# A change to a kernel

A Trainium2 kernel in raw Bass. Each change is traced through the code before it is run; then its result is given, and at the end why.

## The inputs

From the reference program:

~~~python
D_MODEL = 1024
BATCH = 1
SEQ = 512
DEPTH = 1
CHUNK = 64
N_MEM = 256
HEAD_DIM = 64
D_MIX = D_MODEL
FOX_HEADS = D_MIX // 2 // HEAD_DIM
CHK_HEADS = D_MIX // 2 // HEAD_DIM
D_FOX = FOX_HEADS * HEAD_DIM
D_CHK = CHK_HEADS * HEAD_DIM
LEFT_CHUNKS = 8
BAND = (LEFT_CHUNKS + 1) * CHUNK
MAX_REL = 128
N_REL = 2 * MAX_REL + 1
Q_BLOCK = 128
MEM_HEADS = 4
MEM_HEAD_DIM = D_MODEL // MEM_HEADS
D_FF = 4 * D_MODEL
EPS = 1e-6
D_IN = 3 * D_FOX + FOX_HEADS + 3 * D_CHK
D_MIX_2 = D_MODEL
ATT_HEADS = 8
ATT_KV_HEADS = 2
ATT_HEAD_DIM = 64
WINDOW = 128
ATT_BLOCK = 128
GLA_HEADS = 4
GLA_DK = 64
GLA_DV = 128
GLA_GATE_RANK = 16
GLA_TAU = 16.0
GLA_CHUNK = 64
PEER_HEADS = 8
PEER_QDIM = 256
N_KEYS = 128
N_EXPERTS = N_KEYS * N_KEYS
PEER_TOPK = 16
PEER_BLOCK = 128
NORM_EPS = 1e-6
ATT_Q_W = ATT_HEADS * ATT_HEAD_DIM
ATT_KV_W = ATT_KV_HEADS * ATT_HEAD_DIM
GLA_QK_W = GLA_HEADS * GLA_DK
GLA_V_W = GLA_HEADS * GLA_DV
IN_WIDTH = sum(IN_SIZES)
_drawn_inputs = setup_inputs
def setup_inputs(seed=0):
    out = dict(first_inputs(seed))
    for name, value in second_inputs(seed + 1).items():
        if name != "x":
            out[name + "_2"] = value
    return out
def setup_inputs(seed=0):
    import zlib
    import numpy as np
    out = dict(_drawn_inputs(seed))
    spreads = {}
    factors = {'b_ada_2': 6.126,
     'norm1_w_2': 8.0,
     'attn_sinks_2': 8.0,
     'gla_gate_bias_2': 8.0,
     'gla_norm_w_2': 8.0,
     'norm2_w_2': 8.0,
     'peer_wq_2': 7.655,
     'peer_subkeys_2': 7.643,
     'peer_u_2': 8.0,
     'peer_v_2': 7.606,
     'final_norm_w_2': 2.736}
    for name, (base, spread) in spreads.items():
        noise = np.random.default_rng([zlib.crc32(name.encode()), seed]).standard_normal(out[name].shape)
        drawn = base * np.exp(spread * noise) if base else spread * noise
        out[name] = __import__('jax').numpy.asarray(drawn.astype(out[name].dtype))
    for name, factor in factors.items():
        out[name] = (out[name] * factor).astype(out[name].dtype)
    return out
~~~

## The kernel

This version passes the check below. Parts that the changes do not touch are left out, as marked.

~~~python
from contextlib import ExitStack
import numpy as np
import concourse.bass as bass
from concourse import mybir
F32 = mybir.dt.float32
F32R = mybir.dt.float32r
BF16 = mybir.dt.bfloat16
U32 = mybir.dt.uint32
ALU = mybir.AluOpType
ACT = mybir.ActivationFunctionType
AX = mybir.AxisListType
P = 128
TOK = 512
NB = TOK // P
D = 1024
KT = D // P
COLS = 512
# ... lines 18 to 25 left out
MEM = 256
# ... lines 27 to 37 left out
TOPK = 16
SLOTS = PEER_HEADS * TOPK
N_KEYS = 128
CAND_PARTS = [(0, 1, 16), (1, 1, 8), (2, 2, 5), (4, 4, 3), (8, 8, 1)]
CAND = sum(na * nb for _, na, nb in CAND_PARTS)
assert all(any(a0 <= a < a0 + na and TOPK // (a + 1) <= nb for a0, na, nb in CAND_PARTS) for a in range(TOPK))
RING = 8
TURNS = SLOTS // RING
QUARTERS = 4
CHUNKS = 2 * QUARTERS
SHARED = range(1, RING, 2)
W_SLOTS = 3
C_IN, C_OUT, C_MK, C_MV, C_MQ, C_MO, C_FF1, C_FF2, C_IN2, C_OUT2, C_END = (
    0, 12, 16, 20, 24, 28, 32, 40, 64, 74, 76)
G_IN, G_OUT, G_MK, G_MV, G_MQ, G_MO, G_FF1, G_FF2, G_IN2, G_OUT2 = (
    0, 24, 32, 40, 44, 52, 60, 76, 108, 130)
# ... lines 54 to 60 stand in the diff
    return G_OUT2 + LATE.index(event)
(N_MIX, N_Y, N_MEM, N_MEMPRE, N_MEMY, N_FF, N_ATT2, N_PEER) = range(8)
NORMED = [N_MEMPRE, N_FF, N_ATT2, N_PEER]
SCALED = [N_MIX, N_Y, N_MEMPRE, N_MEMY, N_FF, N_ATT2]
STATS = {N_MIX: 0, N_Y: 4, N_MEM: 12, N_MEMPRE: 14, N_FF: 18, N_ATT2: 22, N_PEER: 26}
BLOCKS = {N_MIX: 0, N_Y: 4, N_MEM: 8, N_MEMPRE: 10, N_FF: 14, N_ATT2: 18, N_PEER: 22}
# ... lines 67 to 74 left out
        return "mem", (u - U_MEM) // NB, u % NB, MEM
    return "swa", (u - U_SWA) // NB, u % NB, (P if u % NB == 0 else 2 * P)
def build(nc, A, out):
    ctx = ExitStack()
    with ctx:
        def sb(name, shape, dt=F32):
# ... lines 81 to 86 stand in the diff
        def below(*shapes):
            with ExitStack() as inner:
                return [inner.enter_context(nc.sbuf_tensor(name, shape, dt)) for name, shape, dt in shapes]
        HTH, = below(("h_T_high", [P, KT, TOK], F32R))
        HT = sb("h_T", [P, KT, TOK])
        HTL, = below(("h_T_low", [P, KT, TOK], F32R))
        GATE = sb("gate_rows", [P, 2, D])
        levelmask = sb("level_masks", [P, 8, P])
        FINROW = sb("final_gain_row", [P, D])
        WS, = below(("weights_split", [P, W_SLOTS, KT * COLS], F32R))
        W = sb("weights", [P, W_SLOTS, KT * COLS])
        _, WFL, WFH = below(("mixer_parts", [P, 14848], F32), ("w_forget_low", [P, KT * 72], F32R),
                            ("w_forget_high", [P, KT * 72], F32R))
        FHH, FHL = below(("hidden_high", [P, FF_T, TOK], F32R), ("hidden_low", [P, FF_T, TOK], F32R))
        AREA = sb("area", [P, 16384])
        SCR = sb("scratch", [P, 4096])
        GROW = sb("gain_row", [P, D])
        NWROW = sb("gla_norm_row", [P, COLS])
        ident = sb("ident", [P, P])
# ... lines 106 to 129 left out
        def area(lo, n, **dims):
            v = AREA[:, lo:lo + n]
            return v.rearrange("p (a b) -> p a b", **dims) if dims else v
        fqT, fkT, cqT, ckT = (area(2048 * i, 2048, b=TOK) for i in range(4))
        wf = area(14848, KT * 72)
        fv, cv = area(8192, 2048, b=COLS), area(10240, 2048, b=COLS)
# ... lines 136 to 139 left out
        relb = area(13824, 2048, b=COLS)
        MX, memT = area(0, 2048, b=D), area(2048, 2048, b=MEM)
        mkT, mv, mqT = area(4096, 2048, b=MEM), area(6144, 2048, b=D), area(8192, 4096, b=TOK)
        aqT, akT, av = area(0, 2048, b=TOK), area(2048, 512), area(2560, 512, b=P)
        gqT, gkT = area(3072, 1024, b=TOK), area(4096, 1024, b=TOK)
        gv, gg = area(5120, 2048, b=COLS), area(7168, 2048, b=COLS)
        decay = area(9216, 1024, b=TOK)
        attd = area(10240, 2048, b=COLS)
        atto = area(12288, 3072, b=COLS)
# ... lines 149 to 154 stand in the diff
                               for lo, n in ((0, 2048), (2048, 1024), (3072, 1024)))
        score_bank = [bank[i] for i in (0, 1, 2, 7)]
        ada = SCR[:, 0:3072].rearrange("p (a b) -> p a b", b=D)
        crow = SCR[:, 3072:4096]
        diag = SCR[:, 0:2048].rearrange("p (a b) -> p a b", b=D)
        fade = SCR[:, 0:2048].rearrange("p (a j t) -> p a j t", a=2, j=2)
        masked = SCR[:, 2048:4096].rearrange("p (a b) -> p a b", b=COLS)
        gq2 = HT[:, 0:4, :].rearrange("p (a j) t -> p a j t", a=2)
        gk2 = HT[:, 4:8, :].rearrange("p (a j) t -> p a j t", a=2)
        def scr(lo, n, dt=None, **dims):
            v = SCR[:, lo:lo + n]
            v = v.bitcast(dt) if dt else v
            return v.rearrange("p (a b) -> p a b", **dims) if dims else v
        topv, topi = scr(0, 256, b=TOPK), scr(256, 256, U32, b=TOPK)
        topf, bestv = scr(512, 64, b=TOPK), scr(576, 128, b=TOPK)
# ... lines 170 to 182 stand in the diff
        row1_landed, row2_landed, row3_landed, mem_landed, sub_landed = map(sem, ("row1_landed", "row2_landed", "row3_landed", "mem_landed", "sub_landed"))
        w_landed = [sem(f"w_landed{i}") for i in range(W_SLOTS)]
        ada_landed = [sem(f"ada_landed{i}") for i in range(3)]
        rel_landed = [sem(f"rel_landed{i}") for i in range(4)]
        row_landed = [sem(f"row_landed{i}") for i in range(RING)]
        out_landed = sem("out_landed")
        w_used, ada_used, masks_ready, c_ready = map(sem, ("w_used", "ada_used", "masks_ready", "c_ready"))
        w_split_v, w_split, f_split, ident_ready, level_ready = map(sem, ("w_split_v", "w_split", "f_split", "ident_ready", "level_ready"))
        rstd_ready = sem("rstd_ready")
        scaled, squared, ff_added = map(sem, ("scaled", "squared", "ff_added"))
        ss_ready, xn_ready, tp_done, ht_ready = map(sem, ("ss_ready", "xn_ready", "tp_done", "ht_ready"))
        proj_done, proj_out = sem("proj_done"), sem("proj_out")
        post_ready, x_ready = sem("post_ready"), sem("x_ready")
        f_done, f_log = map(sem, ("f_done", "f_log"))
        diag_ready, gate_done, gate_ready = map(sem, ("diag_ready", "gate_done", "gate_ready"))
        head_ready, sc_done, mx_ready, p_ready = map(sem, ("head_ready", "sc_done", "mx_ready", "p_ready"))
        pt_done, pt_ready, pv_done, y_done = map(sem, ("pt_done", "pt_ready", "pv_done", "y_done"))
        z_done, z_log, decay_ready = map(sem, ("z_done", "z_log", "decay_ready"))
        fade_in, fade_out, gq_ready, gk_ready = map(sem, ("fade_in", "fade_out", "gq_ready", "gk_ready"))
# ... lines 202 to 211 stand in the diff
        act_step, dve_step, pool_step = sem("act_step"), sem("dve_step"), sem("pool_step")
        block = ctx.enter_context(nc.Block())
        chunks = [A["w_in"][i] for i in range(12)]
        for name in ("w_out", "w_mk", "w_mv", "w_mq", "w_mo"):
            chunks += [A[name][i] for i in range(4)]
        for r in range(2):
# ... lines 218 to 237 left out
        def _(sp):
            for b in range(NB):
                sp.dma_start(X[:, b, :], A["x"][b]).then_inc(x_landed[b], 16)
# ... lines 241 to 248 left out
            for c in range(C_END):
                if c >= W_SLOTS:
                    sp.wait_ge(*used(c - W_SLOTS))
                width = chunks[c].shape[-1]
                sp.dma_start(W[:, c % W_SLOTS, 0:width], chunks[c]).then_inc(w_landed[c % W_SLOTS], 16)
# ... lines 254 to 264 left out
                if c == C_OUT + 2:
                    for h in range(HEADS):
# ... lines 267 to 270 left out
                        sp.dma_start(relb[:, h % 4, :], bass.AP(A["rel"].tensor, h * REL_W, [[1, P], [1, TOK]])).then_inc(rel_landed[h % 4], 16)
# ... lines 272 to 279 left out
            sp.wait_ge(proj_done, G_OUT2)
            sp.dma_start(subT, A["subkeys"]).then_inc(sub_landed, 16)
# ... lines 282 to 284 left out
            sp.dma_start(wq[:, 0, :], A["w_pq"][0]).then_inc(wq_landed, 16)
            sp.wait_ge(go_ready, NB)
            for i in range(1, 4):
                sp.dma_start(wq[:, i, :], A["w_pq"][i]).then_inc(wq_landed, 16)
            for b in range(NB):
                sp.wait_ge(fin_ready, b + 1)
                sp.dma_start(out[b], XN[:, b, :]).then_inc(out_landed, 16)
            sp.wait_ge(out_landed, 16 * NB)
        @block.gpsimd
        def _(pool):
            steps = [0]
            def link(ins):
                steps[0] += 1
                ins.then_inc(pool_step, 1)
                pool.wait_ge(pool_step, steps[0])
# ... lines 300 to 306 left out
            pool.affine_select(ident[:], ident[:], [[-1, P]], ALU.not_equal, 1.0, 0, 1).then_inc(ident_ready, 1)
# ... lines 308 to 329 left out
            pool.wait_ge(proj_done, G_OUT2)
# ... lines 331 to 340 left out
            def keys(l):
# ... lines 342 to 344 left out
                pool.tensor_tensor(gk2[:, l % 2], gkT, fade[:, l % 2], ALU.mult).then_inc(gk_ready, 1)
# ... lines 346 to 348 left out
            for l in range(7):
                for b in range(NB):
# ... lines 351 to 354 left out
                    pool.tensor_tensor(attd[:, b, :], attd[:, b, :], masked[:, n % 4, :], ALU.add).then_inc(ga_added, 1)
# ... lines 356 to 359 left out
            for b in range(NB):
                for table in range(2):
                    src = A["peer_v"] if table else A["peer_u"]
                    for r in range(SLOTS):
                        k, turn = r % RING, TURNS * (2 * b + table) + r // RING
                        if table == 0 and r % (SLOTS // QUARTERS) == 0:
                            pool.wait_ge(expert_ready, QUARTERS * b + r // (SLOTS // QUARTERS) + 1)
                        if turn == 0 and k % 4 == 0:
                            pool.wait_ge(proj_done, late("out", NB - 1, k // 4) + 1)
                        pool.wait_ge(slot_free[k], turn + 1)
                        index = bass.IndirectOffsetOnAxis(ap=expert[:, b % 2, r:r + 1], axis=0)
                        pool.indirect_dma_start(ring[k], None, src, index).then_inc(row_landed[k], 16)
        @block.scalar
        def _(act):
            steps = [0]
            def link(ins):
                steps[0] += 1
                ins.then_inc(act_step, 1)
                act.wait_ge(act_step, steps[0])
            def root(i, width):
                act.activation(ssq[:, i:i + 1], ssq[:, i:i + 1], ACT.Sqrt, scale=1.0 / width, bias=epsc[:]).then_inc(ss_ready, 1)
            def normed(n, b):
                i = STATS[n] + b
                act.wait_ge(rstd_ready, NB * NORMED.index(n) + b + 1)
                act.activation(XN[:, b, :], X[:, b, :], ACT.Copy, scale=rstd[:, i:i + 1]).then_inc(xn_ready, 1)
# ... lines 385 to 405 left out
            def evac(g, dst, rows=P, width=COLS, scale=1.0, lo=0):
                act.wait_ge(proj_done, g + 1)
                src = bank[g % 4][0:rows, lo:lo + width]
                act.activation(dst, src, ACT.Copy, scale=scale).then_inc(proj_out, 1)
            def evac_post(s, first, following):
                for half in range(2):
                    for b in range(NB):
                        g = first + NB * half + b
                        to, t = XN[:, b, half * COLS:(half + 1) * COLS], psq[:, s, b, half:half + 1]
                        if s == 2:
                            act.wait_ge(ff_added, NB * half + b + 1)
                            act.activation(bank[NB * half + b][:], to, ACT.Square, accum_out=t).then_inc(proj_out, 1)
                        else:
                            src = bank[g % 4][:]
                            act.wait_ge(proj_done, g + 1)
                            link(act.copy(to, src))
                            act.activation(src, src, ACT.Square, accum_out=t).then_inc(proj_out, 1)
                        if half == 1:
                            act.wait_ge(proj_out, g + 1)
                            link(act.activation(t, t, ACT.Identity, bias=psq[:, s, b, 0:1]))
                            act.activation(t, t, ACT.Sqrt, scale=1.0 / D, bias=epsc[:]).then_inc(post_ready, 1)
# ... lines 427 to 435 left out
            def attention(lo, hi):
                for u in range(lo, hi + 4):
# ... lines 438 to 444 left out
                    if u < hi:
                        kind, h, b, n = unit(u)
# ... lines 447 to 452 left out
                        act.activation(prob[:, u % 4, 0:n], src, ACT.Exp, bias=nmax[:, u:u + 1],
                                       accum_out=rsum[:, u:u + 1]).then_inc(p_ready, 1)
# ... lines 455 to 481 left out
            for b in range(NB):
                for half in range(2):
                    i = STATS[N_Y] + 2 * b + half
                    link(act.activation(HT[:, 2 * b + half, :], XN[:, b, half * COLS:(half + 1) * COLS], ACT.Square,
                                        accum_out=ssq[:, i:i + 1]))
                    root(i, D // 2)
            act.wait_ge(mem_landed, 16)
            for b in range(MB):
                i = STATS[N_MEM] + b
                link(act.activation(AREA[:, 2048 + D * b:2048 + D * (b + 1)], MX[:, b, :], ACT.Square,
                                    accum_out=ssq[:, i:i + 1]))
# ... lines 493 to 495 left out
            for k in range(KT):
                act.wait_ge(tp_done, KT * N_MEM + k + 1)
                act.activation(memT[:, k, :], bank[4 + k % 4][:, 0:MEM], ACT.Copy,
                               scale=gcol[:, GC_MEMKV, k:k + 1]).then_inc(ht_ready, 1)
# ... lines 500 to 516 left out
            for r in range(2):
                for j in range(FF_T):
                    g = G_FF1 + G_ROUND * r + j
                    act.wait_ge(proj_done, g + 1)
                    link(act.activation(bank[g % 4][:], bank[g % 4][:], ACT.Relu))
                    act.activation(bank[g % 4][:], bank[g % 4][:], ACT.Square).then_inc(squared, 1)
                if r == 0:
                    for i in range(2 * NB):
                        act.wait_ge(proj_done, G_FF2 + i + 1)
                        act.copy(XN[:, i % NB, (i // NB) * COLS:(i // NB + 1) * COLS], bank[i][:]).then_inc(proj_out, 1)
# ... lines 527 to 547 left out
            for b in range(NB):
                act.wait_ge(proj_done, g + 18 + b + 1)
                act.activation(gg[:, b, :], bank[(g + 18 + b) % 4][:], ACT.Silu).then_inc(proj_out, 1)
            for i in range(4):
                act.wait_ge(gate_done, i + 1)
                act.copy(GATE[:, i // 2, (i % 2) * COLS:(i % 2 + 1) * COLS], bank[4 + i][:]).then_inc(gate_ready, 1)
            attention(U_SWA, U_END)
            for l in range(len(GLA_HALVES)):
                act.wait_ge(fade_in, l + 1)
                act.activation(fade[:, l % 2], fade[:, l % 2], ACT.Exp, scale=-1.0 / GLA_TAU).then_inc(fade_out, 1)
# ... lines 558 to 562 left out
            for b in range(NB):
                act.wait_ge(go_done, b + 1)
                act.activation(masked[:, b, :], bank[4 + b][:], ACT.Square).then_inc(go_sq, 1)
                act.wait_ge(go_ss, b + 1)
                act.activation(ssy[:, b, :], ssy[:, b, :], ACT.Sqrt, scale=1.0 / GLA_DV, bias=epsc[:]).then_inc(go_rms, 1)
            def evac_late(kind, b):
                for i in range(16 if kind == "query" else 2):
                    g = late(kind, b, i)
# ... lines 571 to 582 stand in the diff
                            k = 4 * i + j
                            ins = act.activation(HT[:, k, b * P:(b + 1) * P], bank[g % 4][:, j * P:(j + 1) * P], ACT.Identity,
                                                 scale=scol[:, 1, k:k + 1], bias=mod[:, 24 + k:25 + k])
                        ins.then_inc(proj_out, 1)
# ... lines 587 to 593 stand in the diff
            def gelus(b):
                act.wait_ge(hid_ready, b + 1)
                act.activation(hid, hid, ACT.Gelu).then_inc(hid_gelu, 1)
            def final_squares(b):
                act.wait_ge(fin_x, b + 1)
                i = 30 + b
                link(act.activation(XN[:, b, :], X[:, b, :], ACT.Square, accum_out=ssq[:, i:i + 1]))
                act.activation(ssq[:, i:i + 1], ssq[:, i:i + 1], ACT.Sqrt, scale=1.0 / D, bias=epsc[:]).then_inc(fin_rms, 1)
            for kind, b in (("mixed", 0), ("mixed", 1), ("out", 0), ("mixed", 2), ("mixed", 3)):
                evac_late(kind, b)
            squares(N_PEER, 0)
            normed(N_PEER, 0)
            evac_late("out", 1)
            evac_late("turn", 0)
# ... lines 608 to 614 stand in the diff
            evac_queries(1)
            exponentials(0)
            for b in range(NB):
                gelus(b)
                act.wait_ge(wgt_ready, b + 1)
                base = TURNS * (2 * b + 1)
                with act.Fori(0, TURNS) as it:
                    for i, k in enumerate(SHARED):
                        act.wait_ge(slot_free[k], it + (base + 1))
                        act.activation(wdiag[:, i, :], ident[:], ACT.Copy,
                                       scale=wgt[:, bass.ds(it * RING + k, 1)]).then_inc(wdiag_ready, 1)
# ... lines 626 to 635 left out
        def _(pe):
# ... lines 637 to 644 left out
            def begin(g, at=None):
                if g >= 4:
                    pe.wait_ge(proj_out, g - 3)
                return bank[g % 4 if at is None else at]
# ... lines 649 to 658 left out
            def tile_T(c, g, x, lo, m, width, wait=None):
                w, ps = arrived(c), begin(g)
                for k in range(KT):
                    if wait is not None:
# ... lines 663 to 665 left out
                ins.then_inc(proj_done, 1)
            def tiles_T(c, g, x, n, width, wait=None):
                for j in range(n):
                    tile_T(c + j // 2, g + j, x, j % 2 * P, P, width, wait if j == 0 else None)
            def tiles_tok(c, g, x, blocks, by_block=False):
                order = [(half, b) for half in range(2) for b in range(blocks)]
                for half, b in sorted(order, key=lambda hb: hb[1]) if by_block else order:
                    w = arrived(c + half)
                    ps = begin(g + b) if half == 0 else bank[(g + b) % 4]
# ... lines 675 to 677 left out
                    if half == 1:
                        ins.then_inc(proj_done, 1)
# ... lines 680 to 687 left out
            def attention(lo, hi):
                def scores(u):
                    kind, h, b, n = unit(u)
                    ps = score_bank[u % 4][:, 0:n]
# ... lines 692 to 712 left out
                def turn(u):
                    n = unit(u)[3]
                    pe.wait_ge(p_ready, u + 1)
                    if u - 2 >= lo:
                        pe.wait_ge(pt_ready, u - 1)
                    for j in range(n // P):
                        ins = pe.transpose(bank[3 + u % 2][:, j * P:(j + 1) * P], prob[:, u % 4, j * P:(j + 1) * P], ident[:])
                    ins.then_inc(pt_done, 1)
                def mix(u):
                    kind, h, b, n = unit(u)
# ... lines 723 to 758 left out
            pe.wait_ge(proj_out, G_OUT)
# ... lines 760 to 772 left out
            for j in range(8):
                w, ps = plain_half(C_MK + j // 2), begin(G_MK + j)[:, 0:MEM]
# ... lines 775 to 779 left out
                ins.then_inc(proj_done, 1)
            for i in range(4):
                w, half = plain_half(C_MV + i), i % 2
                for b in range(MB):
                    g = G_MV + MB * (i // 2) + b
                    ps = begin(g) if half == 0 else bank[g % 4]
# ... lines 786 to 788 left out
                    if half == 1:
                        ins.then_inc(proj_done, 1)
# ... lines 791 to 795 left out
            pe.wait_ge(proj_out, G_MO)
# ... lines 797 to 804 left out
            for r in range(2):
                tiles_T(C_FF1 + C_ROUND * r, G_FF1 + G_ROUND * r, h, FF_T, TOK, wait=None if r else KT * N_FF)
                first = G_FF2 + G_ROUND * r
                pe.wait_ge(proj_out, first)
                for n in range(2):
# ... lines 810 to 812 left out
                    for i, b in order:
# ... lines 814 to 821 left out
                        if i == 3:
                            ins.then_inc(proj_done, 1)
# ... lines 824 to 830 left out
            for b in range(NB):
                w, ps = arrived(c + 2), begin(g + 5 + b)
# ... lines 833 to 835 left out
                ins.then_inc(proj_done, 1)
            tiles_T(c + 3, g + 9, h, 4, TOK)
            tile_T(c + 5, g + 13, h, 0, GLA_RANK, TOK)
            pe.wait_ge(proj_out, g + 14)
# ... lines 840 to 843 left out
            pe.wait_ge(proj_out, G_OUT2)
# ... lines 845 to 851 left out
            def pair(k, q, ki, qi, h):
# ... lines 853 to 869 left out
            for i, (ki, qi) in enumerate([(0, 1), (2, 3), (0, 2), (0, 3), (1, 2), (1, 3)]):
# ... lines 871 to 877 left out
                for h in range(GLA_HEADS):
                    k, q = pair(gk2[:, (l - 1) % 2], gq2[:, (l - 1) % 2], ki, qi, h)
# ... lines 880 to 884 left out
            for b in range(NB):
                for h in range(GLA_HEADS):
                    for j in range(b + 1):
                        a = attd[:, b, :] if j == b else atto[:, pairs[j, b], :]
                        at = 2 * (h % 2) + h // 2
# ... lines 890 to 905 stand in the diff
                    for i, k in enumerate(SHARED):
                        pe.wait_ge(wdiag_ready, n * len(SHARED) + (len(SHARED) * TURNS * b + i + 1))
                        pe.wait_ge(row_landed[k], n * 16 + 16 * (base + 1))
                        for half in range(2):
                            ins = pe.matmul(bank[half][:], wdiag[:, i, :], ring[k][:, half * COLS:(half + 1) * COLS],
                                            start=(first and i == 0), stop=(last and i == len(SHARED) - 1))
# ... lines 912 to 919 stand in the diff
                g = late(kind, b, i)
                if (kind, b, i) == ("turn", 2, 0):
                    pe.wait_ge(proj_out, g)
                    add_rows(0)
                    pe.wait_ge(fin_x, 1)
                if kind == "mixed":
                    pe.wait_ge(go_ready, b + 1)
                    ps = begin(g)
                    for j in range(4):
                        ins = pe.transpose(ps[:, j * P:(j + 1) * P], XN[:, b, (4 * i + j) * P:(4 * i + j + 1) * P], ident[:])
                    ins.then_inc(proj_done, 1)
                elif kind == "out":
                    pe.wait_ge(proj_out, late("mixed", b, 1) + 1)
                    plain_tok(C_OUT2 + i, HT, b, begin(g)[:]).then_inc(proj_done, 1)
                elif kind == "turn":
                    pe.wait_ge(xn_ready, BLOCKS[N_PEER] + b + 1)
                    ps = begin(g)
# ... lines 937 to 943 stand in the diff
                    for k in range(KT):
# ... lines 945 to 962 stand in the diff
            def link(ins):
                steps[0] += 1
                ins.then_inc(dve_step, 1)
                dve.wait_ge(dve_step, steps[0])
            def reciprocal_root(n, b):
# ... lines 968 to 970 left out
            def normed(n):
                for b in range(NB):
# ... lines 973 to 975 left out
                    dve.tensor_scalar(XN[:, b, :], X[:, b, :], rstd[:, i:i + 1], None, ALU.mult).then_inc(xn_ready, 1)
# ... lines 977 to 994 left out
            def add_rounds(n, b):
                to = XN[:, b, n * COLS:(n + 1) * COLS]
                dve.wait_ge(proj_done, G_FF2 + G_ROUND + NB * n + b + 1)
                dve.tensor_tensor(to, to, bank[NB * n + b][:], ALU.add).then_inc(ff_added, 1)
            def add_post(s, landed, value, following):
                dve.wait_ge(landed, value)
                for b in range(NB):
# ... lines 1002 to 1007 left out
                    dve.tensor_tensor(X[:, b, :], X[:, b, :], XN[:, b, :], ALU.add).then_inc(x_ready, 1)
# ... lines 1009 to 1011 left out
            def head_decays(h):
                dve.tensor_scalar(cposh[h % 2][0:72, :], cpos[0:72, :], headsel[0:72, h:h + 1], None, ALU.mult)
                dve.tensor_scalar(cnegh[h % 2][0:72, :], cneg[0:72, :], headsel[0:72, h:h + 1], None, ALU.mult).then_inc(head_ready, 1)
            def attention(lo, hi):
                for u in range(lo, hi + 4):
                    if u < hi:
                        kind, h, b, n = unit(u)
                        dve.wait_ge(sc_done, u + 1)
                        src, mx = score_bank[u % 4][:, 0:n], nmax[:, u:u + 1]
                        if kind == "chk":
# ... lines 1022 to 1026 left out
                            link(dve.tensor_tensor_reduce(out=biased[:, u % 2, 0:n], in0=src, in1=relb[:, h % 4, n - 1::-1],
                                                          scale=1.0, scalar=-3e38, op0=ALU.add, op1=ALU.max, accum_out=mx))
                            dve.tensor_scalar(mx, mx, -1.0, None, ALU.mult).then_inc(mx_ready, 1)
                        elif kind == "swa":
                            link(dve.tensor_reduce(mx, src, AX.X, ALU.max))
                            dve.tensor_scalar(mx, mx, sinks[:, h:h + 1], -1.0, ALU.max, ALU.mult).then_inc(mx_ready, 1)
                        else:
                            dve.tensor_reduce(mx, src, AX.X, ALU.max, negate=True).then_inc(mx_ready, 1)
# ... lines 1035 to 1037 left out
                    if v >= lo:
                        kind, h, b, n = unit(v)
# ... lines 1040 to 1046 left out
                        dve.tensor_scalar(XN[:, b, at:at + w], bank[5 + v % 2][:, 0:w], rinv[:, v:v + 1], None,
                                          ALU.mult).then_inc(y_done, 1)
# ... lines 1049 to 1051 left out
            for r in range(48):
                dve.wait_ge(ada_landed[r % 3], 16 * (r // 3 + 1))
                dve.tensor_tensor_reduce(out=ada[:, r % 3, :], in0=ada[:, r % 3, :], in1=crow, scale=1.0, scalar=0.0,
                                         op0=ALU.mult, op1=ALU.add, accum_out=mod[:, r:r + 1]).then_inc(ada_used, 1)
# ... lines 1056 to 1090 left out
            for b in range(MB):
# ... lines 1092 to 1094 left out
                dve.tensor_scalar(MX[:, b, :], MX[:, b, :], rstd[:, i:i + 1], None, ALU.mult).then_inc(xn_ready, 1)
# ... lines 1096 to 1104 left out
            for i in range(2 * C_ROUND):
                r, j = i // C_ROUND, i % C_ROUND
                if j < FF_T // 2:
                    for t in (2 * j, 2 * j + 1):
# ... lines 1109 to 1111 left out
                        dve.tensor_tensor(FHL[:, t, :], src, FHH[:, t, :].bitcast(F32), ALU.subtract).then_inc(proj_out, 1)
# ... lines 1113 to 1123 left out
            for j in range(2):
                dve.tensor_tensor_scan(fade[:, 0, j, :], fade[:, 1, 0, :], decay[:, j, :], 0.0, ALU.mult, ALU.add).then_inc(decay_ready, 1)
# ... lines 1126 to 1133 left out
            for b in range(NB):
                dve.wait_ge(proj_out, G_IN2 + 18 + b + 1)
                dve.tensor_tensor(gg[:, b, :], gg[:, b, :], NWROW[:], ALU.mult).then_inc(gg_ready, 1)
            attention(U_SWA, U_END)
            def fading(l):
# ... lines 1139 to 1146 left out
                dve.scalar_tensor_tensor(out=f, in0=f, scalar=-1.0, in1=f, op0=ALU.mult, op1=ALU.max).then_inc(fade_in, 1)
            def queries(l):
# ... lines 1149 to 1151 left out
                dve.tensor_tensor(gq2[:, l % 2], gqT, fade[:, l % 2], ALU.mult).then_inc(gq_ready, 1)
# ... lines 1153 to 1155 left out
            for n in range(8 * NB):
# ... lines 1157 to 1168 left out
                for r in range(2):
                    half = slice(2 * P * r, 2 * P * (r + 1))
# ... lines 1171 to 1174 left out
            for b in range(NB):
                dve.wait_ge(go_sq, b + 1)
                dve.tensor_reduce(ssy[:, b, :], masked[:, b, :].rearrange("p (h e) -> p h e", h=GLA_HEADS), AX.X, ALU.add).then_inc(go_ss, 1)
# ... lines 1178 to 1184 left out
            def add_mixed(b):
                dve.wait_ge(proj_out, late("out", b, 1) + 1)
                link(dve.tensor_tensor(XN[:, b, :], XN[:, b, :], GATE[:, 0, :], ALU.mult))
                dve.tensor_tensor(X[:, b, :], X[:, b, :], XN[:, b, :], ALU.add).then_inc(x_ready, 1)
# ... lines 1189 to 1191 left out
            def best_half(vals, pos, src, rest, n):
                for i in range(n):
                    ins = dve.max(vals[:, i, 0:8], src(i))
                link(ins)
                for i in range(n):
                    dve.max_index(pos[:, i, 0:8], vals[:, i, 0:8], src(i))
                    ins = dve.match_replace(rest[:, i, :], vals[:, i, 0:8], src(i), -3e38)
                return ins
# ... lines 1200 to 1206 left out
            def sums(dst, first, second):
                off = 0
                for a0, na, nb in CAND_PARTS:
                    for h in range(2) if na > 1 else (slice(0, 2),):
                        if na > 1:
                            shape = [P, na, nb]
                            to = dst[:, h, off:off + na * nb].rearrange("p (a b) -> p a b", b=nb)
                            ins = dve.tensor_tensor(to, first[:, h, a0:a0 + na, None].broadcast_to(shape),
                                                    second[:, h, None, 0:nb].broadcast_to(shape), ALU.add)
                        else:
                            ins = dve.tensor_tensor(dst[:, :, off:off + nb], second[:, :, 0:nb],
                                                    first[:, :, a0:a0 + 1].broadcast_to([P, 2, nb]), ALU.add)
                    off += na * nb
                return ins
            halves_v = topv.rearrange("p (h s) k -> p s h k", s=2)
            halves_i = topf.rearrange("p (h s) k -> p s h k", s=2)
            def pick(b, q, step):
# ... lines 1224 to 1230 stand in the diff
                elif step == 2:
                    sums(cand, halves_v[:, 0, hs], halves_v[:, 1, hs])
                    link(dve.tensor_copy(topf, topi[:, ls, :]))
                    link(dve.tensor_scalar(halves_i[:, 0], halves_i[:, 0], float(N_KEYS), None, ALU.mult))
                    link(sums(cande, halves_i[:, 0], halves_i[:, 1]))
                    link(best_half(bestv[:, hs, :], bestp, lambda i: cand[:, i, :], candl, 2))
                    link(other_half(bestv[:, hs, :], bestp, candl, 2))
                    link(dve.tensor_copy(bestf, bestp))
                else:
# ... lines 1240 to 1244 left out
                    for i in range(2):
                        ins = dve.tensor_tensor(onehot[i], onehot[i], cande[:, i, None, :].broadcast_to(shape), ALU.mult)
                    link(ins)
                    for i in range(2):
                        ins = dve.tensor_reduce(eid[:, i, :], onehot[i], AX.X, ALU.add)
                    link(ins)
                    dve.tensor_copy(expert[:, b % 2, 2 * TOPK * q:2 * TOPK * (q + 1)].rearrange("p (h k) -> p h k", k=TOPK),
                                    eid).then_inc(expert_ready, 1)
# ... lines 1253 to 1267 stand in the diff
                link(dve.reciprocal(ginv, gsum))
# ... lines 1269 to 1296 stand in the diff
                link(dve.reciprocal(rstd[:, 30 + b:31 + b], ssq[:, 30 + b:31 + b]))
                dve.scalar_tensor_tensor(out=XN[:, b, :], in0=X[:, b, :], scalar=rstd[:, 30 + b:31 + b], in1=FINROW[:],
                                         op0=ALU.mult, op1=ALU.mult).then_inc(fin_ready, 1)
            dve.wait_ge(claimed, 1)
            for k in range(RING):
                dve.sem_inc(slot_free[k], 1)
# ... lines 1303 to 1309 stand in the diff
                            if i < 4 * (QUARTERS - 1):
                                pick(0, i // 4 + 1, i % 4)
                    if c == CHUNKS - 1:
                        prepare(b)
                    hidden(b, c)
                    if b == 1 and c in (1, 2):
# ... lines 1316 to 1332 stand in the diff
    k, n = w.shape
    return w.reshape(k // D, KT, P, n // cols, cols).transpose(3, 0, 2, 1, 4).reshape(-1, P, KT * cols)
def column(v, width=P):
    return v.reshape(-1, width).T
def layouts(i):
# ... lines 1338 to 1340 left out
    a["x"] = i["x"][0].reshape(NB, P, D)
    a["mem"] = i["mem"][0].reshape(MB, P, D).transpose(1, 0, 2)
# ... lines 1343 to 1345 left out
    f = np.zeros((D, 72), np.float32)
# ... lines 1347 to 1389 left out
~~~

## The check

Each version is built for the chip and then run in the instruction-level simulator with its race detector on. The run must end, and the outputs must be finite and agree with the reference within bounds. A version can fail by a data race, a semaphore race, a deadlock, NaN or inf, wrong values, a read of memory that it has not written, or a refusal by the build. The simulator fills memory that was never written with NaN and refuses most reads of bytes that still belong to an earlier tile.

## Change 1, to the kernel above

~~~diff
--- before.py
+++ after.py
@@ -54,7 +54,7 @@
 C_ROUND, G_ROUND = 16, FF_T + 2 * NB
 LATE = [(kind, b, i) for kind, b in (("mixed", 0), ("mixed", 1), ("out", 0), ("mixed", 2), ("mixed", 3), ("out", 1)) for i in range(2)]
 for _b in range(NB):
-    LATE += [("turn", _b, i) for i in range(2)] + [("query", _b, i) for i in range(16)] + [("token", _b, i) for i in range(2)]
+    LATE += [("turn", _b, i) for i in range(2)] + [("query", _b, i) for i in range(16)]
     if _b == 0:
         LATE += [("out", b, i) for i in range(2) for b in (2, 3)]
 def late(*event):
@@ -81,6 +81,8 @@
             return ctx.enter_context(nc.sbuf_tensor(name, shape, dt))
         def sem(name):
             return ctx.enter_context(nc.semaphore(name))
+        with ExitStack() as inner:
+            pair = [inner.enter_context(nc.psum_tensor(f"bank_pair{i}", [P, D], F32)) for i in range(4)]
         bank = [ctx.enter_context(nc.psum_tensor(f"bank{i}", [P, COLS], F32)) for i in range(8)]
         X = sb("x_res", [P, NB, D])
         XN = sb("x_norm", [P, NB, D])
@@ -149,6 +151,9 @@
         glrT = AREA[0:GLA_RANK, 15360:15872]
         wq = area(0, 16384, b=KT * COLS)
         pqT = W[:, 1, 0:2048].rearrange("p (a b) -> p a b", b=P)
+        pqT3 = area(0, 1024, b=P)
+        def query_T(b, i):
+            return pqT3[:, i - 8, :] if b == NB - 1 and i >= 8 else pqT[:, i, :]
         subT = W[:, 1, 2048:4096].rearrange("p (a b) -> p a b", b=N_KEYS)
         left = NWROW[:].rearrange("p (a b) -> p a b", b=N_KEYS)
         prob, probT, biased = (SCR[:, lo:lo + n].rearrange("p (a b) -> p a b", b=COLS)
@@ -170,13 +175,13 @@
         bestp, bestf, eid = scr(704, 32, U32, b=TOPK), scr(736, 32, b=TOPK), scr(768, 32, b=TOPK)
         gates, expert = scr(800, 128, b=TOPK), scr(928, 256, U32, b=SLOTS)
         hid, wgt = scr(1184, 128), scr(1312, 128)
-        hslot, gsum, ginv = scr(1440, 8), scr(1448, 8), scr(1456, 8)
+        gsum, ginv = scr(1448, 8), scr(1456, 8)
         iota = scr(1480, CAND)
         cand, candl, cande = (scr(1536 + 2 * CAND * i, 2 * CAND, b=CAND) for i in range(3))
         ring = [W[:, 2 - 2 * (k // 4), D * (k % 4):D * (k % 4 + 1)] for k in range(RING)]
         onehot = [t[:, 0:TOPK * CAND].rearrange("p (k c) -> p k c", c=CAND)
                   for t in (levelmask[:].rearrange("p a b -> p (a b)"), SCR[:, 2048:3072])]
-        acc = SCR[:, 3072:4096]
+        acc, rowsum = pair[1], SCR[:, 3072:4096]
         wdiag = GROW[:, 0:P * len(SHARED)].rearrange("p (a b) -> p a b", b=P)
         x_landed = [sem(f"x_landed{b}") for b in range(NB)]
         consts_landed, c_landed, rows_landed = map(sem, ("consts_landed", "c_landed", "rows_landed"))
@@ -202,10 +207,10 @@
         ga_done, ga_masked, ga_added, ga_out = map(sem, ("ga_done", "ga_masked", "ga_added", "ga_out"))
         go_done, go_sq, go_ss, go_rms, go_ready = map(sem, ("go_done", "go_sq", "go_ss", "go_rms", "go_ready"))
         gg_ready = sem("gg_ready")
-        wq_landed, sub_done, top_done = map(sem, ("wq_landed", "sub_done", "top_done"))
+        wq_landed, sub_done, top_done, token_ready = map(sem, ("wq_landed", "sub_done", "top_done", "token_ready"))
         gate_in, gate_exp, expert_ready, claimed = map(sem, ("gate_in", "gate_exp", "expert_ready", "claimed"))
         slot_free = [sem(f"slot_free{i}") for i in range(RING)]
-        hid_copied, hid_ready, hid_gelu, wgt_ready = map(sem, ("hid_copied", "hid_ready", "hid_gelu", "wgt_ready"))
+        hid_ready, hid_gelu, wgt_ready = map(sem, ("hid_ready", "hid_gelu", "wgt_ready"))
         wdiag_ready = sem("wdiag_ready")
         fin_x, fin_rms, fin_ready = map(sem, ("fin_x", "fin_rms", "fin_ready"))
         eps_ready = sem("eps_ready")
@@ -571,12 +576,12 @@
                     half = slice(i * COLS, (i + 1) * COLS)
                     if kind == "mixed":
                         evac(g, HT[:, 4 * i:4 * i + 4, b * P:(b + 1) * P])
-                    elif kind in ("out", "token"):
+                    elif kind == "out":
                         evac(g, XN[:, b, half])
                     elif kind == "query":
-                        if b > 0 and i % 4 == 0:
+                        if b > 0 and i % 4 == 0 and query_T(b, i).tensor is pqT.tensor:
                             act.wait_ge(sub_done, QUARTERS * (b - 1) + i // 4 + 1)
-                        evac(g, pqT[:, i, :], width=P)
+                        evac(g, query_T(b, i), width=P)
                     else:
                         act.wait_ge(proj_done, g + 1)
                         for j in range(4):
@@ -587,7 +592,6 @@
             def evac_queries(b):
                 evac_late("turn", b)
                 evac_late("query", b)
-                evac_late("token", b)
             def exponentials(b):
                 act.wait_ge(gate_in, b + 1)
                 act.activation(gates, gates, ACT.Exp).then_inc(gate_exp, 1)
@@ -608,7 +612,6 @@
             squares(N_PEER, 1)
             normed(N_PEER, 1)
             evac_late("query", 0)
-            evac_late("token", 0)
             for i in range(2):
                 for b in (2, 3):
                     evac(late("out", b, i), XN[:, b, i * COLS:(i + 1) * COLS])
@@ -890,16 +893,19 @@
                         ins = pe.matmul(bank[4 + b][:, h * P:(h + 1) * P], a[:, at * P:(at + 1) * P],
                                         gv[:, j, h * GLA_DV:(h + 1) * GLA_DV], start=(j == 0), stop=(j == b))
                 ins.then_inc(go_done, 1)
-            def key_scores(b):
+            def key_scores(b, q):
                 pe.wait_ge(sub_landed, 16)
-                for q in range(QUARTERS):
-                    pe.wait_ge(proj_out, late("query", b, 4 * q + 3) + 1)
-                    if b > 0:
-                        pe.wait_ge(top_done, QUARTERS * (b - 1) + q + 1)
-                    for s in range(4):
-                        ins = pe.matmul(bank[4 + q][:, s * P:(s + 1) * P], pqT[:, 4 * q + s, :], subT[:, 4 * q + s, :],
-                                        start=True, stop=True)
-                    ins.then_inc(sub_done, 1)
+                pe.wait_ge(proj_out, late("query", b, 4 * q + 3) + 1)
+                if QUARTERS * b + q >= 2:
+                    pe.wait_ge(top_done, QUARTERS * b + q - 1)
+                for s in range(4):
+                    ins = pe.matmul(bank[6 + q % 2][:, s * P:(s + 1) * P], query_T(b, 4 * q + s), subT[:, 4 * q + s, :],
+                                    start=True, stop=True)
+                ins.then_inc(sub_done, 1)
+            def token_rows(b):
+                for k in range(KT):
+                    ins = pe.transpose(bank[4 + k // 4][:, k % 4 * P:(k % 4 + 1) * P], HT[:, k, b * P:(b + 1) * P], ident[:])
+                ins.then_inc(token_ready, 1)
             def add_rows(b):
                 base = TURNS * (2 * b + 1)
                 def turn(n, first, last):
@@ -912,8 +918,16 @@
                         ins.then_inc(slot_free[k], 1)
                 if b > 0:
                     pe.wait_ge(fin_x, b)
+                if b + 1 < NB:
+                    pe.wait_ge(wgt_ready, b + 1)
+                    token_rows(b + 1)
                 turn(0, True, False)
-                with pe.Fori(1, TURNS - 1) as it:
+                with pe.Fori(1, TURNS // 2) as it:
+                    turn(it, False, False)
+                if b + 1 < NB:
+                    key_scores(b + 1, 2)
+                    key_scores(b + 1, 3)
+                with pe.Fori(TURNS // 2, TURNS - 1) as it:
                     turn(it, False, False)
                 turn(TURNS - 1, False, True)
             for kind, b, i in LATE:
@@ -937,7 +951,7 @@
                     for j in range(4):
                         ins = pe.transpose(ps[:, j * P:(j + 1) * P], XN[:, b, (4 * i + j) * P:(4 * i + j + 1) * P], ident[:])
                     ins.then_inc(proj_done, 1)
-                elif kind == "query":
+                else:
                     pe.wait_ge(wq_landed, 64)
                     pe.wait_ge(proj_out, late("turn", b, 1) + 1)
                     ps = begin(g)
@@ -945,18 +959,20 @@
                         at = k * COLS + (i % 4) * P
                         ins = pe.matmul(ps[:, 0:P], wq[:, i // 4, at:at + P], HT[:, k, b * P:(b + 1) * P], start=(k == 0), stop=(k == KT - 1))
                     ins.then_inc(proj_done, 1)
-                else:
-                    ps = begin(g)
-                    for j in range(4):
-                        ins = pe.transpose(ps[:, j * P:(j + 1) * P], HT[:, 4 * i + j, b * P:(b + 1) * P], ident[:])
-                    ins.then_inc(proj_done, 1)
-                    if i == 1 and b < 3:
-                        key_scores(b)
+                    if i == 15 and b < NB - 1:
+                        key_scores(b, 0)
+                        key_scores(b, 1)
+                    if i == 15 and b == 0:
+                        token_rows(0)
+                if (kind, b, i) == ("out", NB - 1, 1):
+                    key_scores(0, 2)
+                    key_scores(0, 3)
             pe.wait_ge(proj_out, G_OUT2 + len(LATE))
             for b in range(1, NB):
+                if b == 2:
+                    key_scores(3, 0)
+                    key_scores(3, 1)
                 add_rows(b)
-                if b == 1:
-                    key_scores(3)
         @block.vector
         def _(dve):
             steps = [0]
@@ -1224,7 +1240,7 @@
                 ls, hs = slice(4 * q, 4 * q + 4), slice(2 * q, 2 * q + 2)
                 if step == 0:
                     dve.wait_ge(sub_done, QUARTERS * b + q + 1)
-                    link(best_half(topv[:, ls, :], topi[:, ls, :], lambda i: bank[4 + q][:, i * P:(i + 1) * P], left, 4))
+                    link(best_half(topv[:, ls, :], topi[:, ls, :], lambda i: bank[6 + q % 2][:, i * P:(i + 1) * P], left, 4))
                 elif step == 1:
                     other_half(topv[:, ls, :], topi[:, ls, :], left, 4).then_inc(top_done, 1)
                     dve.wait_ge(top_done, QUARTERS * b + q + 1)
@@ -1253,15 +1269,11 @@
                     if q == QUARTERS - 1:
                         dve.tensor_tensor(gates, bestv, bestv[:, :, 0:1].broadcast_to([P, PEER_HEADS, TOPK]), ALU.subtract).then_inc(gate_in, 1)
             def hidden(b, c):
-                base = TURNS * 2 * b + 2 * c
-                with dve.Fori(0, 2) as it:
-                    for k in range(RING):
-                        dve.wait_ge(row_landed[k], it * 16 + 16 * (base + 1))
-                        dve.tensor_tensor_reduce(out=ring[k], in0=ring[k], in1=XN[:, b, :], scale=1.0, scalar=0.0,
-                                                 op0=ALU.mult, op1=ALU.add, accum_out=hslot[:, k:k + 1]).then_inc(slot_free[k], 1)
-                    dve.wait_ge(slot_free[RING - 1], it + (base + 2))
-                    dve.tensor_copy(hid[:, bass.ds(it * RING + 2 * RING * c, RING)], hslot).then_inc(hid_copied, 1)
-                    dve.wait_ge(hid_copied, it + (TURNS * b + 2 * c + 1))
+                for r in range(2 * RING * c, 2 * RING * (c + 1)):
+                    k, turn = r % RING, TURNS * 2 * b + r // RING
+                    dve.wait_ge(row_landed[k], 16 * (turn + 1))
+                    dve.tensor_tensor_reduce(out=ring[k], in0=ring[k], in1=pair[2][:], scale=1.0, scalar=0.0,
+                                             op0=ALU.mult, op1=ALU.add, accum_out=hid[:, r:r + 1]).then_inc(slot_free[k], 1)
             def prepare(b):
                 dve.wait_ge(gate_exp, b + 1)
                 link(dve.tensor_reduce(gsum, gates, AX.X, ALU.add))
@@ -1269,28 +1281,26 @@
                 dve.tensor_tensor(gates, gates, ginv[:, :, None].broadcast_to([P, PEER_HEADS, TOPK]), ALU.mult)
                 if b > 0:
                     dve.wait_ge(fin_x, b)
-                link(dve.memset(acc, 0.0))
+                dve.wait_ge(proj_out, late("turn", 2, 0) if b == 0 else G_OUT2 + len(LATE))
+                link(dve.memset(acc[:], 0.0))
             def weights(b):
                 dve.wait_ge(hid_gelu, b + 1)
                 dve.tensor_tensor(wgt, hid, gates.rearrange("p h k -> p (h k)"), ALU.mult).then_inc(wgt_ready, 1)
                 dve.wait_ge(wgt_ready, b + 1)
-            def weighted(b, t):
+            def weighted(b, t, last=False):
                 base = TURNS * (2 * b + 1)
                 mine = [k for k in range(RING) if k not in SHARED]
                 for i, k in enumerate(mine):
                     dve.wait_ge(row_landed[k], t * 16 + 16 * (base + 1))
                     dve.wait_ge(slot_free[mine[i - 1]], t + (base + (2 if i else 1)))
-                    dve.scalar_tensor_tensor(out=acc, in0=ring[k], scalar=wgt[:, bass.ds(t * RING + k, 1)],
-                                             in1=acc, op0=ALU.mult, op1=ALU.add).then_inc(slot_free[k], 1)
+                    dve.scalar_tensor_tensor(out=rowsum if last and k == mine[-1] else acc[:], in0=ring[k], scalar=wgt[:, bass.ds(t * RING + k, 1)],
+                                             in1=acc[:], op0=ALU.mult, op1=ALU.add).then_inc(slot_free[k], 1)
             def add_experts(b):
                 for k in (RING - 1, RING - 2):
                     dve.wait_ge(slot_free[k], TURNS * 2 * (b + 1) + 1)
-                for half in range(2):
-                    s = slice(half * COLS, (half + 1) * COLS)
-                    ins = dve.tensor_tensor(acc[:, s], acc[:, s], bank[half][:], ALU.add)
-                link(ins)
-                link(dve.tensor_tensor(acc, acc, GATE[:, 1, :], ALU.mult))
-                dve.tensor_tensor(X[:, b, :], X[:, b, :], acc, ALU.add).then_inc(fin_x, 1)
+                link(dve.tensor_tensor(rowsum, rowsum, pair[0][:], ALU.add))
+                link(dve.tensor_tensor(rowsum, rowsum, GATE[:, 1, :], ALU.mult))
+                dve.tensor_tensor(X[:, b, :], X[:, b, :], rowsum, ALU.add).then_inc(fin_x, 1)
             def final_norm(b):
                 dve.wait_ge(row3_landed, 16)
                 dve.wait_ge(fin_rms, b + 1)
@@ -1303,7 +1313,7 @@
             for step in range(4):
                 pick(0, 0, step)
             for b in range(NB):
-                dve.wait_ge(proj_out, late("token", b, 1) + 1)
+                dve.wait_ge(token_ready, b + 1)
                 for c in range(CHUNKS):
                     if b == 0:
                         for i in range(4) if c == 0 else range(2 * c + 2, 2 * c + 4):
@@ -1316,17 +1326,19 @@
                         reciprocal_root(N_PEER, c + 1)
                     if b > 0 and c == 0:
                         final_norm(b - 1)
+                dve.wait_ge(slot_free[RING - 1], TURNS * (2 * b + 1) + 1)
                 dve.sem_inc(hid_ready, 1)
                 weights(b)
                 if b + 1 < NB:
                     for t in range(TURNS):
-                        weighted(b, t)
+                        weighted(b, t, t == TURNS - 1)
                         pick(b + 1, t // 4, t % 4)
                         if b == 0 and t in (4, 8):
                             add_mixed(1 + t // 4)
                 else:
-                    with dve.Fori(0, TURNS) as it:
+                    with dve.Fori(0, TURNS - 1) as it:
                         weighted(b, it)
+                    weighted(b, TURNS - 1, True)
                 add_experts(b)
             final_norm(NB - 1)
 def pack(w, cols=HALF):
~~~

### Trace

1. Hunks in order.
 - `LATE` loses its eight `token` events.
 - `pair[0..3]`, PSUM [P, 1024], is allocated and released before `bank`.
 - `pqT3` is AREA columns 0..1023, chosen by `query_T` for block 3, i≥8.
 - `hslot` goes; `acc` becomes `pair[1]`; `rowsum` takes SCR 3072..4095.
 - `token_ready` is added and `hid_copied` removed.
 - ACT drops its token evacuations.
 - `key_scores(b, q)` uses bank 6 + q%2; `token_rows` fills banks 4 and 5; both are issued from new places on PE.
 - DVE `pick` reads bank 6 + q%2.
 - `hidden` is unrolled and reads `pair[2]`, accumulating into `hid[:, r]`.
 - `prepare` waits on `proj_out`; `weighted` sends its last result to `rowsum`; `add_experts` reads `pair[0]`.

2. Aliasing. `pair` takes 4 × 4 KiB, all 16 KiB, then leaves its stack before the eight 2 KiB banks are entered. The same release-and-reallocate idiom serves `below` in SBUF. Taken in order, pair[0] is banks 0,1, pair[1] is 2,3 and pair[2] is 4,5. PE's `def pair(k, q, ki, qi, h)` is local to the PE function, and no printed PE line indexes the outer list.

3. Operand legality. `hidden` has `in0=ring[k]` in SBUF and `in1=pair[2][:]` in PSUM. `weighted` has SBUF `ring[k]` and PSUM `acc[:]`. `add_experts` has SBUF `rowsum` and PSUM `pair[0][:]`. The Trainium skill's PSUM page permits VectorE one tensor input from PSUM and fp32 writes there, and each instruction has only one. No GpSimd or DMA operand moves to PSUM.

4. Event numbers. `LATE` has 12 + 4·18 + 4 = 88 events. ACT's order is mixed/out, turn 0, query 0, out (2,0),(3,0),(2,1),(3,1), then turn 1 and query 1, the same as the list. `late` is computed everywhere, so banks g%4 follow on both engines.

5. Key scores for block 0. After query (0,15), PE issues q=0 and q=1 (no `top_done` wait), writing banks 6 and 7. The gated-output users of banks 4..7 are behind `pe.wait_ge(go_ready, b + 1)` in the earlier mixed events. Next come `token_rows(0)`, then the out events through (3,1). Then q=2 waits `top_done` ≥ 1 and q=3 waits ≥ 2. Can DVE supply those? It runs `pick(0,0,*)`, passes `token_ready` ≥ 1, and at c=0 runs `pick(0,1,*)` before any `hidden`. Yes. Bank 6 is then reused only after `pick(0,0)` step 1, whose `top_done` follows step 0's reads.

6. Middle blocks. (1,0) and (1,1) wait `top_done` 3 and 4, given by pick(0,2) at c=1 and pick(0,3) at c=3. (1,2) and (1,3) stand inside `add_rows(0)` after turns 0..7 and wait 5 and 6, given at DVE t=1 and t=5. DVE needs sub_done 7 at t=8. Could DVE at t=8 and PE hold each other? PE's turns 0..7 need rows freed by DVE turns 0..6 only, already issued by t=8. No cycle arises. For block 2: (2,0),(2,1) wait 7, 8 after `fin_x` ≥ 1, already met; (2,2),(2,3) wait 9, 10 inside `add_rows(1)`, given at t=1 and t=5. Block 3: 11, 12 before `add_rows(2)`, from t=9 and t=13 of block 1; then 13, 14 inside it. Each sub_done count matches `QUARTERS * b + q + 1`, with issue order equal to count order.

7. pqT reuse. Queries of block 3 are evacuated before (2,2) and (2,3) read `pqT[:, 8..15]`. Does the evacuation clobber them? i≥8 of block 3 goes to `pqT3`, so those columns stay. For i<8, (2,0) and (2,1) precede turn 3 on PE; `evac` waits the later `proj_done`, and the Trainium skill's TensorE page says matmuls complete in program order. The same order covers blocks 1 and 2, so for the queries that go to `pqT` the outcome does not hinge on whether `query_T(b, i).tensor is pqT.tensor` compares true. If it is true at block 3 for i<8, the waits are sub_done 9 and 10, both raised earlier.

8. `pqT3` overlays `wq[:, 0]` (columns 0..4095). That chunk is read for i=0..3. The first write is query (3,8)'s evacuation, after its `proj_done`, and block 3 is the last user. No conflict remains.

9. Token rows. PE transposes HT slice k into bank 4 + k//4 at column (k%4)·128, so features 0..1023 lie in order across pair[2]. For blocks 1..3 it first waits `wgt_ready` b+1. Do all `hidden(b)` reads of banks 4,5 finish first? `weights(b)` is later on DVE, after gelu, and the skill describes VectorE's queue as strict FIFO; the `slot_free[7]` wait at 16(2b+1)+1 also counts the last `hidden` read: 17 for b=0, 113 for b=3. The HT columns are evacuated before each block's queries, whose wait on `late("turn", b, 1) + 1` precedes on PE.

10. Removed `hid_copied`. It guarded the copy from `hslot`. Now r runs 0..127; r=0 waits `row_landed[0]` ≥ 16(32b+1), r=127 waits `row_landed[7]` ≥ 16(32b+16), matching the pool's turn formula. `hid` is complete when slot 7's last instruction completes, before `sem_inc(hid_ready, 1)`.

11. `acc` in banks 2,3 is the main suspicion: late events use the same banks. Block 0: `prepare` waits `proj_out` ≥ `late("turn", 2, 0)`, so every earlier event is evacuated. PE stops at turn (2,0), runs `add_rows(0)` on banks 0,1 and waits `fin_x` 1 before `begin`. From `memset` to `add_experts(0)` nobody else touches 2,3. Blocks 1..3 wait all 88 evacuations, after which PE uses only 0,1 and 4..7. DVE's `acc` and PE thus stay on different banks.

12. Can that new wait in `prepare(1)` hang? ACT must evacuate queries 2 and 3 before `gelus(1)`. Lines 626-635 are left out. The old PE code already waited for all late evacuations before `add_rows(1)`, while ACT's second `Fori` turn needs PE to free slots, so those evacuations must precede that loop; the printed loop head places no evacuation between `gelus` and it. Their rstd inputs come from DVE at b=1, c=1,2, ahead of c=7. No cycle.

13. Last sum. Slots 0,2,4,6 chain through `slot_free`; at t=15, k=6 writes `rowsum` from acc, for block 3 after `Fori(0, 15)` as well. `add_experts` waits slots 7 and 6 at 32(b+1)+1, covering both PE's banks 0,1 and `rowsum`. The memset initializes both acc banks before the first read.

14. Weighing: no fault was found. The riskiest access is `acc` in banks 2,3, shared with late projections; the added `proj_out` wait in `prepare` and PE's `fin_x` wait close it. Residual doubt is the PSUM overlay and the left-out ACT lines. The forecast is a pass.

Verdict before the run: it passes the check (chance of passing: 83 in 100).

### Result

The version read memory that it had not written, or went out of bounds.

~~~text
RuntimeError: Attempt to read data for psum tensor bank_pair2 (id: 3) accessed memory that's potentially conflicting with
  - bank4 (line 86, 
~~~

## Trying a fix

The message refuses a read through `bank_pair2`, whose bytes conflict with `bank4`; it is cut after `bank4 (line 86,`. `token_rows` transposes into `bank[4 + k // 4]`, then `hidden` reads the same bytes as `pair[2][:]`. The `with ExitStack() as inner:` block gave those bytes two tensors, so the written data belongs to `bank4` and not to the released pair. The same slip stands in `add_experts`: `turn` in `add_rows` writes `bank[0]` and `bank[1]`, and `pair[0][:]` reads them. A repair has to give writer and reader one tensor. Writing through `pair` on PE would meet its local `def pair(k, q, ki, qi, h)`, so the allocation is the place: keep the four pairs allocated and make each `bank` a half of one.

~~~diff
--- before.py
+++ after.py
@@ -82,7 +82,6 @@
         def sem(name):
             return ctx.enter_context(nc.semaphore(name))
-        with ExitStack() as inner:
-            pair = [inner.enter_context(nc.psum_tensor(f"bank_pair{i}", [P, D], F32)) for i in range(4)]
-        bank = [ctx.enter_context(nc.psum_tensor(f"bank{i}", [P, COLS], F32)) for i in range(8)]
+        pair = [ctx.enter_context(nc.psum_tensor(f"bank_pair{i}", [P, D], F32)) for i in range(4)]
+        bank = [pair[i // 2][:, i % 2 * COLS:(i % 2 + 1) * COLS] for i in range(8)]
         X = sb("x_res", [P, NB, D])
         XN = sb("x_norm", [P, NB, D])
~~~

Every bank access now names the pair that `hidden`, `add_experts` and `acc` use, so no second owner remains. Four pairs of 4 KiB fill the same 16 KiB per partition, and each bank view starts on a 2 KiB boundary. The new risk is that a left-out line uses a bank in a way an access pattern does not allow; the printed uses only slice it. A later race or wait fault could also have been hidden. A pass is likely. Chance of passing: 82 in 100.

The patched version passed the check.

The run confirms that one allocation per pair satisfies the check; the patched version was not run on a chip. The patch moves no data and adds no wait, so it only quiets the check while the same work runs at the same addresses, and it gives up no part of the change. The left-out lines that use a bank were not read; only the passing run speaks for them. "Every bank access now names the pair that `hidden`, `add_experts` and `acc` use" is too wide: `bank[6]` and `bank[7]` are halves of `pair[3]`, which none of those three uses.

## Why change 1 failed

The deciding rule is the stated check: most reads of bytes that still belong to an earlier tile are refused. A wait such as the one on `token_ready` orders the read, but does not change the owner.

Before the change each PSUM bank had a single name, `hidden` took its rows from `XN`, and `acc` lay in SBUF, so no PSUM read in the printed lines crossed names. `acc` stays clear of the fault after the change too, since `pair[1]` is written by `memset` before any read under that name.

On a chip (not run), the Trainium skill's PSUM page says tensors aliasing a bank share physical PSUM. Both views are F32 and `token_ready` orders the read after the transposes, so likely only the checker objects.

The trace in hindsight. Step 2 has the addresses right, but its conclusion that the overlay is safe was wrong. It closed the overlay with "The same release-and-reallocate idiom serves `below` in SBUF", a closure by precedent. It checked addresses but not which name wrote the bytes that each read needs.

The precedent does not match where printed: `FHH` is read as `FHH[:, t, :].bitcast(F32)`, under its own name. Here the written name is `bank` and the read name is `pair`.

Step 9 repeated the omission, saying the features "lie in order across pair[2]": true of the addresses, silent on the owner. Placing `bank[4 + k // 4]` in `token_rows` beside `pair[2][:]` in `hidden` would have shown the mismatch, given the stated check.

Step 13 also passed `add_experts`. Step 14 was wrong that there was no fault to find and in its forecast of a pass. It did keep "the PSUM overlay" as a residual doubt, but ranked `acc` as riskiest, though `pair[1]` is the one alias written under its own name before it is read.

To carry over. When a change gives the same SBUF or PSUM bytes a second tensor name by releasing and reallocating, list for every read the name under which those bytes were last written. Correct addresses and semaphores alone do not satisfy a checker that tracks the owning tensor; slices of one allocation do.
